# A change to a kernel

A Trainium2 kernel in raw Bass. Each change is traced through the code before it is run; then its result is given, and at the end why.

## The inputs

From the reference program:

~~~python
D_MODEL = 1024
BATCH = 1
SEQ = 512
DEPTH = 2
DEC_BATCH = 1
DEC_SEQ = 32
PAST_LEN = 256
CHUNK = 64
Q_BLOCK = 128
HEAD_DIM = 64
N_DIFF_HEADS = D_MODEL // 256
N_SB_HEADS = D_MODEL // 128
N_FOX_HEADS = D_MODEL // HEAD_DIM
DIFF_W = N_DIFF_HEADS * 2 * HEAD_DIM
SB_W = N_SB_HEADS * HEAD_DIM
FOX_W = N_FOX_HEADS * HEAD_DIM
ROPE_DIM = HEAD_DIM // 4
ROPE_THETA = 500000.0
N_EXPERTS = 16
N_GROUPS = 4
EXPERTS_PER_GROUP = N_EXPERTS // N_GROUPS
TOP_K = 2
D_EXPERT = D_MODEL // 2
N_EVEN = (DEPTH + 1) // 2
N_ODD = DEPTH // 2
FORGET_BIAS_INIT = 3.0
EPS = 1e-6
kernel_name = 'hybrid_stream_diff_sb_fox_moe_step'
_drawn_inputs = setup_inputs
def setup_inputs(seed: int = 0) -> dict:
    key = jax.random.key(seed)
    ks = iter(jax.random.split(key, 40))
    def nrm(shape, scale=1.0):
        return jax.random.normal(next(ks), shape, jnp.float32) * scale
    D = D_MODEL
    return {
        'x_prompt': nrm((BATCH, SEQ, D)),
        'x_sample': nrm((DEC_BATCH, DEC_SEQ, D)),
        'c_prompt': nrm((BATCH, D)),
        'c_sample': nrm((DEC_BATCH, D)),
        'cache_diff_k': nrm((N_EVEN, DEC_BATCH, PAST_LEN, N_DIFF_HEADS, 2 * HEAD_DIM)),
        'cache_diff_v': nrm((N_EVEN, DEC_BATCH, PAST_LEN, N_DIFF_HEADS, 2 * HEAD_DIM)),
        'cache_sb_k': nrm((N_EVEN, DEC_BATCH, PAST_LEN, N_SB_HEADS, HEAD_DIM)),
        'cache_sb_v': nrm((N_EVEN, DEC_BATCH, PAST_LEN, N_SB_HEADS, HEAD_DIM)),
        'cache_fox_k': nrm((N_ODD, DEC_BATCH, PAST_LEN, N_FOX_HEADS, HEAD_DIM)),
        'cache_fox_v': nrm((N_ODD, DEC_BATCH, PAST_LEN, N_FOX_HEADS, HEAD_DIM)),
        'cache_fox_logf': jax.nn.log_sigmoid(FORGET_BIAS_INIT + nrm((N_ODD, DEC_BATCH, PAST_LEN, N_FOX_HEADS))),
        'w_ada': nrm((DEPTH, D, 6 * D), 0.5 * D ** -0.5),
        'b_ada': nrm((DEPTH, 6 * D), 0.02),
        'norm_mix': 1.0 + nrm((DEPTH, D), 0.02),
        'norm_ffn': 1.0 + nrm((DEPTH, D), 0.02),
        'w_in_even': nrm((N_EVEN, D, 3 * DIFF_W + 3 * SB_W), D ** -0.5),
        'w_out_even': nrm((N_EVEN, DIFF_W + SB_W, D), (DIFF_W + SB_W) ** -0.5),
        'diff_lq1': nrm((N_EVEN, HEAD_DIM), 0.1),
        'diff_lk1': nrm((N_EVEN, HEAD_DIM), 0.1),
        'diff_lq2': nrm((N_EVEN, HEAD_DIM), 0.1),
        'diff_lk2': nrm((N_EVEN, HEAD_DIM), 0.1),
        'diff_subln': 1.0 + nrm((N_EVEN, 2 * HEAD_DIM), 0.02),
        'w_in_odd': nrm((N_ODD, D, 3 * FOX_W + N_FOX_HEADS), D ** -0.5),
        'b_forget': FORGET_BIAS_INIT + nrm((N_ODD, N_FOX_HEADS), 0.1),
        'w_out_odd': nrm((N_ODD, FOX_W, D), FOX_W ** -0.5),
        'w_router': nrm((D, N_EXPERTS), D ** -0.5),
        'b_router': nrm((N_EXPERTS,), 0.01),
        'w_gate': nrm((DEPTH, N_EXPERTS, D, D_EXPERT), D ** -0.5),
        'w_up': nrm((DEPTH, N_EXPERTS, D, D_EXPERT), D ** -0.5),
        'w_down': nrm((DEPTH, N_EXPERTS, D_EXPERT, D), D_EXPERT ** -0.5),
        'norm_final': 1.0 + nrm((D,), 0.02),
    }
def setup_inputs(seed=0):
    import zlib
    import numpy as np
    out = dict(_drawn_inputs(seed))
    spreads = {}
    factors = {}
    for name, (base, spread) in spreads.items():
        noise = np.random.default_rng([zlib.crc32(name.encode()), seed]).standard_normal(out[name].shape)
        drawn = base * np.exp(spread * noise) if base else spread * noise
        out[name] = __import__('jax').numpy.asarray(drawn.astype(out[name].dtype))
    for name, factor in factors.items():
        out[name] = (out[name] * factor).astype(out[name].dtype)
    return out
~~~

## The kernel

This version passes the check below. Parts that the changes do not touch are left out, as marked.

~~~python
from contextlib import ExitStack
import numpy as np
import concourse.bass as bass
from concourse import mybir
F32 = mybir.dt.float32
F32R = mybir.dt.float32r
BF16 = mybir.dt.bfloat16
I32 = mybir.dt.int32
ALU = mybir.AluOpType
ACT = mybir.ActivationFunctionType
X = mybir.AxisListType.X
P = 128
D = 1024
KD = D // P
# ... lines 15 to 23 left out
DE = D // 2
KE = DE // P
# ... lines 26 to 48 left out
def encoder_step(nc, a, out, rope_dram):
    ctx = ExitStack()
    with ctx:
        def sb(name, shape, dt=F32):
            return ctx.enter_context(nc.sbuf_tensor(name, shape, dt))
        def sems(prefix, *names):
            return {n: ctx.enter_context(nc.semaphore(f"{prefix}_{n}")) for n in names}
# ... lines 56 to 61 left out
        def r32(ap):
            return bass.AP(tensor=rounded[ap.tensor.name], offset=ap.offset, ap=ap.ap)
        def f32(ap):
            return r32(ap).bitcast(F32)
# ... lines 66 to 122 left out
        g = sems("g", "settled", "phase", "const", "load_x", "load_small", "load_rest", "load_rope", "pre_w", "setup")
        out_sems = sems("out", "kv0_0", "kv0_1", "kv1_0", "kv1_1", "y")
        phase_no = {"pe": 0, "act": 0, "dve": 0, "pool": 0}
        def phase_end(name, eng):
            phase_no[name] += 1
            eng.drain()
            eng.sem_inc(g["phase"], 1)
            eng.wait_ge(g["phase"], 4 * phase_no[name])
        def settle(eng):
            eng.sem_inc(g["settled"], 1)
# ... lines 133 to 223 left out
        AD = sems("ada", "w0", "w1", "bias", "mv", "part", "sum", "row", "stored", "mix", "ffn", "out")
# ... lines 225 to 250 left out
        def ada_copy(act, c, acc, pre=False):
            act.wait_ge(AD["mv"], 2 * c + 2)
            act.wait_ge(AD["sum"], c)
            act.activation(ada_part(pre), acc[:, :], ACT.Copy).then_inc(AD["part"], 1)
# ... lines 255 to 292 left out
        def ada_pe(pe):
            pe.sem_inc(AD["w0"], 48)
            pe.sem_inc(AD["w1"], 48)
# ... lines 296 to 309 left out
        def ada_act(act):
# ... lines 311 to 317 left out
            act.activation(r32(wf[:, 0, :]), wf[:, 1, :], ACT.Copy).then_inc(g["const"], 1)
            phase_end("act", act)
        def ada_dve(dve):
# ... lines 321 to 326 left out
            dve.tensor_tensor(r32(wf[:, 1, :]), wf[:, 1, :], f32(wf[:, 0, :]), ALU.subtract)
# ... lines 328 to 330 left out
        NORM = sems("norm", "square", "rstd", "scaled", "shifted", "tr", "ev_a", "ev_v", "self", "gain", "shift_v")
# ... lines 332 to 342 left out
        def norm_act(act, name):
# ... lines 344 to 346 left out
            def evacuate(t):
                if name.startswith("norm_mix"):
                    for u in (2 * t, 2 * t + 1):
                        act.wait_ge(s["tr"], 10 * o + u + 1)
                        act.activation(r32(part_of(hT, u)), bank_of(u), ACT.Copy).then_inc(s["ev_a"], 1)
                else:
                    act.wait_ge(s["tr"], 10 * o + 2 * t + 1)
                    act.activation(part_of(hT, 2 * t), bank_of(2 * t), ACT.Copy).then_inc(s["ev_a"], 1)
# ... lines 355 to 415 left out
        def evac(dve, name, t):
            s, o = NORM, NORM_NO[name]
            if name.startswith("norm_mix"):
                for u in (2 * t, 2 * t + 1):
                    dve.wait_ge(s["ev_a"], EV_A[o] + u + 1)
                    dve.tensor_tensor(r32(part_of(hT2, u)), bank_of(u), f32(part_of(hT, u)), ALU.subtract).then_inc(s["ev_v"], 1)
# ... lines 422 to 424 left out
        def norm_pool(pool, name):
            s, o = NORM, NORM_NO[name]
            if name.startswith("norm_mix"):
                for flat in (hT_flat, hT2_flat):
                    pool.tensor_copy(r32(flat[:, KD * TOK:HT_LEN]), ones[:, 0:P - DEC])
# ... lines 430 to 458 left out
        RT = sems("rt", "logits", "e", "turned", "self", "mask", "pos", "cnt", "rows", "near", "far", "map", "slots", "h")
# ... lines 460 to 471 left out
        def tile_cols(flat, k, t):
            c = TOK * k + P * t
            return r32(flat[:, c:c + P])
# ... lines 475 to 478 left out
        FU = sems("fu", "raw0", "raw1", "hi", "lo", "mm", "ev_a", "ev_v")
# ... lines 480 to 487 left out
        def fuse_load(sp, l, b):
            g_b = NB * l + b
            if b >= 1:
                sp.wait_ge(FU["lo"], 4 * g_b)
# ... lines 492 to 501 left out
        def fuse_high(act, l, b, q):
# ... lines 503 to 507 left out
            act.activation(r32(fu_hi[b % 2][:, c]), fu_raw[:, c], ACT.Copy).then_inc(FU["hi"], 1)
        def fuse_low(dve, l, b, q):
            dve.wait_ge(FU["hi"], 4 * (NB * l + b) + q + 1)
            c = slice(2 * BW * q, 2 * BW * (q + 1))
            dve.tensor_tensor(r32(fu_lo[b % 2][:, c]), fu_raw[:, c], f32(fu_hi[b % 2][:, c]), ALU.subtract).then_inc(FU["lo"], 1)
        def fuse_product(pe, l, n, k0, k1):
# ... lines 514 to 516 left out
            hi, lo = r32(by_row(fu_hi[b % 2])), r32(by_row(fu_lo[b % 2]))
            for k in range(k0, k1):
                if t == 0 and k % 2 == 0:
                    pe.wait_ge(FU["lo"], 4 * (NB * l + b) + k // 2 + 1)
                if k == 0 and n >= 2:
                    fuse_rows_out(pe, l, n - 2)
                last = split_product(bank[n % 2][:, 0:BW], tile_cols(hT_flat, k, t), tile_cols(hT2_flat, k, t),
                                     hi[:, k, :], lo[:, k, :], k == 0, k == KD - 1)
# ... lines 525 to 542 left out
        def fuse_rows_act(act, l, n):
            b, t = n // TILES, n % TILES
            if n < NB * TILES and t % 2 == 0:
                act.wait_ge(FU["mm"], UNITS * l + n + 1)
                fuse_rows_free(act, l, b)
                act.activation(fu_rows[b % 2][0:rows(t), t, :], bank[n % 2][0:rows(t), 0:BW], ACT.Copy).then_inc(FU["ev_a"], 1)
# ... lines 549 to 566 left out
        F0 = sems("f0", "past0", "past1", "lam", "rope_self", "roped", "tr", "tr_ev", "o_ev")
        DF = sems("df", "s", "m", "e", "self_v", "w", "pt", "pt_ev", "pv", "sq", "ss", "self_a", "rs", "normed")
        SB = sems("sb", "z", "self_a", "e", "sp", "r", "tri", "w", "pv")
# ... lines 570 to 868 left out
        def even_act(act):
# ... lines 870 to 879 left out
            def diff_turned(u):
# ... lines 881 to 885 left out
                if t < NT:
                    act.activation(f0_pt[0][:, 0:r * n], fx_bank(u, 0)[:, 0:r * n], ACT.Copy).then_inc(DF["pt_ev"], 1)
                else:
                    act.activation(f0_pt[0][:, 0:2 * r], fx_bank(u, 0)[:, 0:2 * r], ACT.Copy)
                    act.activation(f0_pt[0][0:DEC, 2 * r:3 * r], fx_bank(u, 0)[0:DEC, 2 * r:3 * r],
                                   ACT.Copy).then_inc(DF["pt_ev"], 1)
# ... lines 892 to 934 left out
            def q_out(i):
# ... lines 936 to 938 left out
                act.activation(f0_qT[:, 0:SEQ], fx_bank(TILES * i, 0)[:, :], ACT.Copy, scale=HD ** -0.5).then_inc(F0["tr_ev"], 1)
            def late_out(i):
                act.wait_ge(F0["tr"], 3 * i + 3)
                act.activation(f0_kT[:, SEQ:SEQ + PAST + DEC], bank[7][:, 0:PAST + DEC], ACT.Copy)
                act.activation(f0_qT[:, SEQ:TOK], bank[7][:, PAST + DEC:PAST + 2 * DEC], ACT.Copy,
# ... lines 944 to 1125 left out
        FG = sems("fg", "pe", "act", "dve", "self_a")
# ... lines 1127 to 1129 left out
        FX = sems("fx", "past0", "past1", "tr", "tr_ev", "s", "m", "e", "p", "pt", "pt_ev", "pv", "o_ev", "self_v")
# ... lines 1131 to 1182 left out
        def fox_pe(pe):
            for k in range(KD):
                w_hi, w_lo = (r32(wf[:, i, N_FOX * k:N_FOX * k + P]) for i in range(2))
                for acc, c0, c1 in ((bank[7], 0, SEQ), (bank[6], SEQ, TOK)):
                    r_hi, r_lo = r32(hT[:, k, c0:c1]), r32(hT2[:, k, c0:c1])
# ... lines 1188 to 1302 left out
        def fox_act(act):
# ... lines 1304 to 1313 left out
            def turned(u):
# ... lines 1315 to 1318 left out
                for h in range(2):
                    act.wait_ge(FX["pt"], 2 * u + h + 1)
                    if t < NT:
                        act.activation(fx_pt[h][:, 0:r * n], fx_bank(u, h)[:, 0:r * n], ACT.Copy).then_inc(FX["pt_ev"], 1)
                    else:
                        act.activation(fx_pt[h][:, 0:2 * r], fx_bank(u, h)[:, 0:2 * r], ACT.Copy)
                        act.activation(fx_pt[h][0:DEC, 2 * r:3 * r], fx_bank(u, h)[0:DEC, 2 * r:3 * r],
                                       ACT.Copy).then_inc(FX["pt_ev"], 1)
            def q_out(i):
# ... lines 1328 to 1330 left out
                act.activation(fx_qT[i % 2][:, 0:SEQ], fx_bank(TILES * i, 0)[:, :], ACT.Copy, scale=HD ** -0.5).then_inc(FX["tr_ev"], 1)
            def late_out(i):
                act.wait_ge(FX["tr"], 3 * i + 3)
                act.activation(fx_kT[i % 2][:, SEQ:SEQ + PAST + DEC], bank[7][:, 0:PAST + DEC], ACT.Copy)
                act.activation(fx_qT[i % 2][:, SEQ:TOK], bank[7][:, PAST + DEC:PAST + 2 * DEC], ACT.Copy,
# ... lines 1336 to 1347 left out
            act.activation(d3_b[32:32 + N_FOX, :], d2_b[0:N_FOX, :], ACT.Copy).then_inc(FG["act"], 1)
            act.wait_ge(FG["dve"], FG_DVE["rest"])
            act.activation(d3_b[64:64 + N_FOX, :], fg_res, ACT.Copy).then_inc(FG["act"], 1)
            fuse_rows_act(act, 1, 2)
            act.wait_ge(FG["pe"], FG_PE["turned"])
            act.activation(logf[:, 0:NT, :], bank[4][:, 0:NT * N_FOX].rearrange("p (t h) -> p t h", h=N_FOX), ACT.Copy)
            act.activation(logf[0:DEC, 6, :], bank[4][0:DEC, NT * N_FOX:TILES * N_FOX], ACT.Copy).then_inc(FG["act"], 1)
# ... lines 1355 to 1458 left out
        OUT = sems("outp", "w0", "w1", "hi", "lo", "mm", "ev", "add", "add_v")
# ... lines 1460 to 1474 left out
        def out_pe(pe, l):
            s = OUT
            for n in range(2):
                hi, lo = (r32(v.rearrange("p (k c) -> p k c", k=KD)) for v in (out_hi[n], ring[:, 1 - n, :]))
                for k in range(KD):
                    if k % 2 == 0:
                        pe.wait_ge(s["lo"], len(OUT_PIECES) * l + (k + 2 if n == 0 else 8 + k // 2 + 1))
                    for t in range(TILES):
                        u = TILES * n + t
                        if k == 0 and u >= 8:
                            pe.wait_ge(s["ev"], 10 * l + u - 7)
                        last = split_product(bank[u % 8][:, :], tile_cols(hT2_flat, k, t), tile_cols(hT_flat, k, t),
                                             hi[:, k, :], lo[:, k, :], k == 0, k == KD - 1)
                        if k == KD - 1:
                            last.then_inc(s["mm"], 1)
            phase_end("pe", pe)
        def kv_stored(eng, l):
            for n in range(2):
                eng.wait_ge(out_sems[f"kv{l}_{n}"], 16 * 2 * NB)
        def out_act(act, l):
            act.activation(r32(hT2_flat[:, KD * TOK:HT_LEN]), ones[:, 0:P - DEC], ACT.Copy)
            for n, hi, low, mix in OUT_PIECES:
                act.wait_ge(OUT[f"w{n}"], 16 * l + 16)
                if n == 1:
                    kv_stored(act, l)
                act.activation(r32(hi), mix, ACT.Copy).then_inc(OUT["hi"], 1)
            phase_end("act", act)
        def out_dve(dve, l):
            s = OUT
            for i, (n, hi, low, mix) in enumerate(OUT_PIECES):
                dve.wait_ge(s["hi"], len(OUT_PIECES) * l + i + 1)
                dve.tensor_tensor(r32(low), mix, f32(hi), ALU.subtract).then_inc(s["lo"], 1)
            kv_stored(dve, l)
            dve.wait_ge(AD["out"], 32 * (l + 1))
            for u in range(2 * TILES):
                n, t = u // TILES, u % TILES
                r = rows(t)
                dve.wait_ge(s["mm"], 10 * l + u + 1)
                if u - 2 in OUT_DVE:
                    dve.wait_ge(s["add_v"], len(OUT_DVE) * l + OUT_DVE.index(u - 2) + 1)
                if u >= 2 and u - 2 in OUT_POOL:
                    dve.wait_ge(s["add"], len(OUT_POOL) * l + OUT_POOL.index(u - 2) + 1)
                dve.tensor_tensor(o_tmp[0:r, u % 2, :], bank[u % 8][0:r, :], bc[0:r, G1, group(t), CB * n:CB * n + CB],
                                  ALU.mult).then_inc(s["ev"], 1)
                if u in OUT_DVE:
                    dve.wait_ge(s["ev"], 10 * l + u + 1)
                    out_add(dve, u).then_inc(s["add_v"], 1)
            phase_end("dve", dve)
        def out_add(eng, u):
            n, t = u // TILES, u % TILES
            r, c = rows(t), slice(CB * n, CB * n + CB)
            return eng.tensor_tensor(x[0:r, t, c], x[0:r, t, c], o_tmp[0:r, u % 2, :], ALU.add)
        OUT_DVE = (5, 7, 9)
        OUT_POOL = [u for u in range(2 * TILES) if u not in OUT_DVE]
        def out_pool(pool, l):
            for i, u in enumerate(OUT_POOL):
                pool.wait_ge(OUT["ev"], 10 * l + u + 1)
                out_add(pool, u).then_inc(OUT["add"], 1)
            phase_end("pool", pool)
        MO = sems("mo", "wg0", "wg1", "wu0", "wu1", "wd0", "wd1", "hi_g", "hi_u", "hi_d", "lo_g", "lo_u", "lo_d",
                  "lop_g", "lop_u", "lop_d", "x", "tx", "xh", "xl", "g", "sg", "u", "a", "at", "ah", "al", "d", "ev", "y", "now_tok", "now_out")
        m_x = arena[:, 0:1024]
        m_xh = arena[:, 1024:2048].rearrange("p (k c) -> p k c", k=KD)
        m_xl = arena[:, 2048:3072].rearrange("p (k c) -> p k c", k=KD)
        m_sg = arena[:, 3072:3584]
        m_a = arena[:, 3584:4096]
        m_ah = arena[:, 4096:4608].rearrange("p (k c) -> p k c", k=KE)
        m_al = arena[:, 4608:5120].rearrange("p (k c) -> p k c", k=KE)
        m_y = arena[:, 8192:9216]
# ... lines 1544 to 1549 stand in the diff
            i = {"first": 0, "last": 1, "end": 2, "last-1": 3}[which]
            return eng.value_load(n_items[0:1, i:i + 1], min_val=(0, 8, 9, 7)[i], max_val=2 * MAX_ITEMS)
        def first_item(eng, l):
# ... lines 1553 to 1567 stand in the diff
        e_rows = rt[0:NE, 3200:3200 + TOK]
        rt2 = arena[:, 10240:14336]
        slot_hot = rt2[:, 0:1280].rearrange("p (n s) -> p n s", s=P)
        item_ge = rt2[:, 1280:1540].rearrange("p (n i) -> p n i", i=MAX_ITEMS + 1)
        item_hot = rt2[:, 1540:1790].rearrange("p (n i) -> p n i", i=MAX_ITEMS)
        item_val = rt2[:, 1790:2290].rearrange("p (n i) -> p n i", i=2 * MAX_ITEMS)
        row_no, item_0, slot_no = rt2[:, 2290:2300], rt2[:, 2300:2326], rt2[:, 2326:2454]
        slot_of, slot_in, items_below = rt2[:, 2454:2464], rt2[:, 2464:2474], rt2[:, 2474:2484]
        row_of, unused, second = rt2[:, 2484:2509], rt2[:, 2509:2534], rt2[:, 2534:2559]
        assert MAX_ITEMS == 25
        def rv(i, n=TILES * NE):
            return rt[:, 96 * i:96 * i + n]
        def route_pe(pe, l):
            s = RT
            pe.wait_ge(s["e"], l + 1)
            for t in range(TILES):
                last = nc.tensor.transpose(bank[0][0:rows(t), NE * t:NE * t + NE], e_rows[:, cols(t)], ident[0:NE, 0:NE])
            last.then_inc(s["turned"], 1)
            pe.wait_ge(s["mask"], l + 1)
            nc.tensor.matmul(bank[1][:, 0:TILES * NE], before_b[:, :], mask_b[:, :], start=True, stop=False, skip_group_check=True)
            for e in range(TILES):
                m = mask_b[:, NE * e:NE * e + NE].unsqueeze(1).to_broadcast([P, TILES - e, NE])
                last = nc.tensor.matmul(bank[1][:, NE * (e + 1):NE * (TILES + 1)].rearrange("p (t e) -> p t e", e=NE),
                                        ones_b[:, :], m, start=False, stop=e == TILES - 1, skip_group_check=True)
            last.then_inc(s["pos"], 1)
            for c in range(2):
                pe.wait_ge(s[("near", "far")[c]], l + 1)
                for t in range(TILES):
                    r, ct = rows(t), TILES * c + t
                    last = nc.tensor.matmul(bank[2][:, 0:2 * MAX_ITEMS], slot_hot[0:r, ct, :], item_val[0:r, ct, :],
                                            start=ct == 0, stop=ct == 2 * TILES - 1)
            last.then_inc(s["map"], 1)
            phase_end("pe", pe)
        def route_act(act, l):
            s = RT
            act.preload_act_table_set("natural_log_exp_and_others")
            act.wait_ge(s["logits"], l + 1)
            act.activation(e_rows[:, 0:SEQ], bank[6][0:NE, :], ACT.Exp, scale=-1.0)
            act.activation(e_rows[:, SEQ:TOK], bank[7][0:NE, 0:DEC], ACT.Exp, scale=-1.0).then_inc(s["e"], 1)
            first = layer_first(act, l)
            split_high(act, "g", first, 0, 1, 2, 3)
            split_high(act, "u", first, 0, 1)
            phase_end("act", act)
        def route_pool(pool, l):
            s = RT
            pool.iota(rt[:, 2400:2416], pattern=[[-1, NE]], base=NE, channel_multiplier=0, allow_small_or_imprecise_dtypes=True)
            pool.iota(rt[:, 2416:2420], pattern=[[-1, NG]], base=NG, channel_multiplier=0, allow_small_or_imprecise_dtypes=True)
            pool.iota(rt[:, 2432:2432 + MAX_ITEMS], pattern=[[1, MAX_ITEMS]], base=0, channel_multiplier=0,
                      allow_small_or_imprecise_dtypes=True)
            pool.iota(rt[:, 2960:3040], pattern=[[0, NE], [P, TILES]], base=0, channel_multiplier=0,
                      allow_small_or_imprecise_dtypes=True)
            pool.iota(row_no.rearrange("p (c t) -> p c t", c=2), pattern=[[TOK, 2], [P, TILES]], base=1, channel_multiplier=1,
                      allow_small_or_imprecise_dtypes=True)
            pool.iota(item_0, pattern=[[P, MAX_ITEMS + 1]], base=0, channel_multiplier=0, allow_small_or_imprecise_dtypes=True)
# ... lines 1622 to 1630 left out
        def item_rows_in(pool, n, i):
            pool.tensor_copy(now_tok[:, :], slot_tok[:, bass.ds(i, 1)]).then_inc(MO["now_tok"], 1)
            pool.wait_ge(MO["now_tok"], n + 1)
            settle(pool)
            pool.indirect_dma_start(m_x, None, moe_in, bass.IndirectOffsetOnAxis(now_tok[:, :], 0),
                                    bounds_check=TOK - 1, oob_is_err=False).then_inc(MO["x"], 16)
        def item_rows_out(pool, n, i):
            pool.tensor_copy(now_out[:, :], slot_out[:, bass.ds(i, 1)]).then_inc(MO["now_out"], 1)
            pool.wait_ge(MO["now_out"], n + 1)
            settle(pool)
            pool.indirect_dma_start(moe_out, bass.IndirectOffsetOnAxis(now_out[:, :], 0), m_y, None,
                                    bounds_check=2 * TOK - 1, oob_is_err=False).then_inc(MO["y"], 16)
        def route_dve(dve, l):
# ... lines 1644 to 1694 left out
            lk.do(dve.tensor_tensor(above, cnt.unsqueeze(2).to_broadcast([P, NE, TILES]),
                                    rt[:, 2960:3040].rearrange("p (e j) -> p e j", j=TILES), ALU.is_gt))
            lk.do(dve.tensor_reduce(nt_, above, X, ALU.add))
            lk.do(dve.tensor_tensor_scan(end, ones[:, 0:NE], nt_, 0.0, ALU.mult, ALU.add))
            lk.do(dve.tensor_tensor(st, end, nt_, ALU.subtract))
            lk.do(dve.tensor_scalar(st, st, float(P), None, ALU.mult))
            lk.do(dve.tensor_copy(dst[:, 0:NT * NE], bank[1][:, 0:NT * NE]))
            lk.do(dve.memset(dst[:, NT * NE:TILES * NE], 0.0))
            lk.do(dve.tensor_copy(dst[0:DEC, NT * NE:TILES * NE], bank[1][0:DEC, NT * NE:TILES * NE]))
            lk.do(dve.tensor_tensor(T3(dst, NE), T3(dst, NE), bt(st, NE), ALU.add))
            for c, oh in enumerate((oh1, oh2)):
                lk.do(dve.tensor_tensor(tmp, dst, oh, ALU.mult))
                lk.do(dve.tensor_reduce(slot_of[:, TILES * c:TILES * (c + 1)], T3(tmp, NE), X, ALU.add))
            n = 2 * TILES
            wide = lambda v, k: v.unsqueeze(2).to_broadcast([P, n, k])
            lk.do(dve.tensor_tensor(item_ge, wide(slot_of, MAX_ITEMS + 1), item_0.unsqueeze(1).to_broadcast([P, n, MAX_ITEMS + 1]), ALU.is_ge))
            lk.step(dve.tensor_reduce(items_below, item_ge[:, :, 1:MAX_ITEMS + 1], X, ALU.add))
            lk.do(dve.tensor_tensor(item_hot, item_ge[:, :, 0:MAX_ITEMS], item_ge[:, :, 1:MAX_ITEMS + 1], ALU.subtract))
            lk.step(dve.scalar_tensor_tensor(out=slot_in, in0=items_below, scalar=-float(P), in1=slot_of, op0=ALU.mult, op1=ALU.add))
            lk.step(dve.tensor_tensor(item_val[:, :, 0:MAX_ITEMS], item_hot, wide(row_no, MAX_ITEMS), ALU.mult))
            lk.do(dve.tensor_tensor(item_val[:, :, MAX_ITEMS:2 * MAX_ITEMS], item_hot,
                                    wide(gates[:, :, :].rearrange("p c t -> p (c t)"), MAX_ITEMS), ALU.mult))
            for c in range(2):
                ct = slice(TILES * c, TILES * (c + 1))
                dve.tensor_tensor(slot_hot[:, ct, :], bt(slot_no, P), be(slot_in[:, ct], P), ALU.is_equal).then_inc(s[("near", "far")[c]], 1)
            dve.wait_ge(s["map"], l + 1)
            lk.step(dve.tensor_copy(slot_gate[:, :], bank[2][:, MAX_ITEMS:2 * MAX_ITEMS]))
            lk.do(dve.tensor_scalar(row_of, bank[2][:, 0:MAX_ITEMS], -1.0, None, ALU.add))
            lk.step(dve.tensor_scalar(unused, row_of, 0.0, 4.0 * TOK, ALU.is_lt, ALU.mult))
            lk.do(dve.tensor_scalar(second, row_of, float(TOK), -float(TOK), ALU.is_ge, ALU.mult))
            lk.do(dve.tensor_tensor(row_of, row_of, unused, ALU.add))
            lk.step(dve.tensor_copy(slot_out[:, :], row_of))
            lk.do(dve.scalar_tensor_tensor(out=slot_tok[:, :], in0=second, scalar=1.0, in1=row_of, op0=ALU.mult, op1=ALU.add))
            dve.drain().then_inc(s["slots"], 1)
            grid = rt[0:1, 2560:2560 + MAX_ITEMS * NE].rearrange("p (n e) -> p n e", e=NE)
            lk.do(dve.tensor_tensor(grid, item[0:1, :].unsqueeze(2).to_broadcast([1, MAX_ITEMS, NE]),
                                    end[0:1, :].unsqueeze(1).to_broadcast([1, MAX_ITEMS, NE]), ALU.is_ge))
            ie = rt[0:1, 2304:2304 + MAX_ITEMS]
            lk.do(dve.tensor_reduce(ie, grid, X, ALU.add))
            lk.do(dve.tensor_scalar(ie, ie, float(NE - 1), None, ALU.min))
            lk.do(dve.tensor_copy(item_expert[:, :], ie))
            lk.step(dve.tensor_copy(n_items[:, 0:1], total[:, :]))
            lk.step(dve.tensor_scalar(n_items[:, 1:2], end[0:1, NE - 1:NE], total[:, :], 1.0, ALU.add, ALU.subtract))
            lk.step(dve.tensor_tensor(n_items[:, 2:3], end[0:1, NE - 1:NE], total[:, :], ALU.add))
            lk.do(dve.tensor_scalar(n_items[:, 3:4], end[0:1, NE - 1:NE], total[:, :], 2.0, ALU.add, ALU.subtract))
            lk.do(dve.tensor_tensor(total[:, :], total[:, :], end[0:1, NE - 1:NE], ALU.add))
            if l == 0:
                lk.do(dve.tensor_copy(n_items[:, 4:5], total[:, :]))
            rt_self[0] += lk.n
            first = layer_first(dve, l)
            split_low(dve, "g", first, 0, 2, 3)
            split_low(dve, "u", first, 0)
            phase_end("dve", dve)
# ... lines 1748 to 1758 stand in the diff
                load(c, 0)
            o = NORM_NO[f"norm_ffn{l}"]
            sp.wait_ge(NORM["shifted"], 3 * o + 3)
            sp.wait_ge(NORM["shift_v"], 2 * o + 2)
            sp.dma_start(moe_in[0:SEQ, :].rearrange("(t p) d -> p t d", p=P), h_rows[:, 0:NT, :]).then_inc(RT["h"], 16)
            sp.dma_start(moe_in[SEQ:TOK, :], h_rows[0:DEC, NT, :]).then_inc(RT["h"], 16)
            sp.wait_ge(g["phase"], PH[f"route{l}"])
            first, last, end = first_item(sp, l), item_no(sp, "last"), item_no(sp, "end")
            def expert(n):
                i = nc.s_assert_within(n - first, 0, MAX_ITEMS - 1, skip_runtime_bounds_check_because="n is an item of this layer")
                return sp.value_load(item_expert[0:1, bass.ds(i, 1)], min_val=0, max_val=NE - 1)
            def turn(n, down):
                e = expert(n + 1)
                sp.wait_ge(s["g"], n + 1)
                load("g", e)
                sp.wait_ge(s["u"], n + 1)
                load("u", e)
                if down:
                    e = expert(n)
                    sp.wait_ge(s["d"], n)
                    load("d", e)
            turn(first, False)
# ... lines 1781 to 1788 stand in the diff
                    sp.dma_start(arena[:, 2 * D * t:2 * D * (t + 1)].rearrange("p (c d) -> p c d", c=2),
                                 moe_out.rearrange("(c n) d -> n c d", c=2)[P * t:P * (t + 1), :, :]).then_inc(CO[f"y{t}"], 32)
                else:
                    for c in range(2):
                        sp.dma_start(c_y[t][c][0:DEC, :], moe_out[TOK * c + SEQ:TOK * (c + 1), :]).then_inc(CO[f"y{t}"], 16)
        def moe_pe(pe, l):
            s = MO
            first, last = first_item(pe, l), item_no(pe, "last")
            def turn_rows(n):
                pe.wait_ge(s["x"], 16 * n + 16)
                settle(pe)
                xk = m_x.rearrange("p (j k) -> p k j", k=KD)
                for half in range(2):
                    for k in range(4):
                        last_ = nc.tensor.transpose(bank[half][:, P * k:P * k + P], xk[:, 4 * half + k, :], ident[:, :])
                    last_.then_inc(s["tx"], 1)
            def wait_piece(c, n, q):
                if q == 1:
                    pe.wait_ge(s[f"lop_{c}"], n if c == "d" else n + 1)
                else:
                    pe.wait_ge(s[f"lo_{c}"], 3 * n + (1, 0, 2, 3)[q])
            def gate_or_up(c, n):
                if c == "g":
                    pe.wait_ge(s["xh"], 2 * n + 2)
                    pe.wait_ge(s["xl"], 2 * n + 2)
                    pe.wait_ge(s["sg"], n)
                else:
                    pe.wait_ge(s["a"], n)
                acc = bank[2 if c == "g" else 3][:, :]
                hi, lo = (r32(v[c].rearrange("p (k c) -> p k c", k=KD)) for v in (m_high, m_low))
                for k in range(KD):
                    if k % 2 == 0:
                        wait_piece(c, n, k // 2)
                    last_ = split_product(acc, r32(m_xh[:, k, :]), r32(m_xl[:, k, :]), hi[:, k, :], lo[:, k, :],
                                          k == 0, k == KD - 1)
                last_.then_inc(s[c], 1)
            def turn_act(n):
                pe.wait_ge(s["a"], n + 1)
                settle(pe)
                ak = m_a.rearrange("p (j k) -> p k j", k=KE)
# ... lines 1829 to 1837 stand in the diff
                        c = slice(CB * h, CB * h + CB)
                        last_ = split_product(bank[4 + h][:, :], r32(m_ah[:, k, :]), r32(m_al[:, k, :]), hi[:, k, c],
                                              lo[:, k, c], k == 0, k == KE - 1)
                last_.then_inc(s["d"], 1)
            turn_rows(first)
            gate_or_up("g", first)
            turn_rows(first + 1)
            gate_or_up("u", first)
            turn_act(first)
            with pe.Fori(first + 1, last) as n:
                gate_or_up("g", n)
                turn_rows(n + 1)
                gate_or_up("u", n)
                down_before(n)
                turn_act(n)
            gate_or_up("g", last)
# ... lines 1854 to 1860 stand in the diff
            act.preload_act_table(ACT.Silu)
            first, last = first_item(act, l), item_no(act, "last")
            if l == 0:
                act.sem_inc(s["hi_d"], 4)
            def split(c, n, *pieces):
                split_high(act, c, n, *pieces)
            def rows_high(n):
                for half in range(2):
                    act.wait_ge(s["tx"], 2 * n + half + 1)
                    act.activation(r32(m_xh[:, 4 * half:4 * half + 4, :]),
                                   bank[half][:, :].rearrange("p (k c) -> p k c", k=4), ACT.Copy).then_inc(s["xh"], 1)
            def silu(n):
                act.wait_ge(s["g"], n + 1)
                act.wait_ge(s["a"], n)
                act.activation(m_sg, bank[2][:, :], ACT.Silu).then_inc(s["sg"], 1)
            def act_high_before(n):
                act.wait_ge(s["at"], n)
                act.activation(r32(m_ah), bank[6][:, :].rearrange("p (k c) -> p k c", k=KE), ACT.Copy).then_inc(s["ah"], 1)
            def results_before(n, stored):
                act.wait_ge(s["d"], n)
                if stored is not None:
                    act.wait_ge(s["y"], 16 * stored)
                i = nc.s_assert_within(n - 1 - first, 0, MAX_ITEMS - 1, skip_runtime_bounds_check_because="n - 1 is an item of this layer")
                for h in range(2):
                    act.activation(m_y[:, CB * h:CB * h + CB], bank[4 + h][:, :], ACT.Copy,
                                   scale=slot_gate[:, bass.ds(i, 1)]).then_inc(s["ev"], 1)
            rows_high(first)
            def turn(n, before, stored=None):
                if before:
                    act_high_before(n)
                split("u", n, 2, 3)
                silu(n)
                if before:
                    split("d", n, 0, 1, 2, 3)
                split("g", n + 1, 0, 1)
                act.wait_ge(s["u"], n + 1)
                rows_high(n + 1)
                split("g", n + 1, 2, 3)
                if before:
                    results_before(n, stored)
                split("u", n + 1, 0, 1)
            turn(first, False)
            turn(first + 1, True)
            last_1 = item_no(act, "last-1")
            with act.Fori(first + 1, last_1) as m:
                turn(m + 1, True, m)
            act_high_before(last)
# ... lines 1908 to 1916 stand in the diff
            s = MO
            first, last = first_item(dve, l), item_no(dve, "last")
            if l == 0:
                dve.sem_inc(s["lo_d"], 3)
            def split(c, n, *pieces):
                split_low(dve, c, n, *pieces)
            def rows_low(n):
                for half in range(2):
                    dve.wait_ge(s["xh"], 2 * n + half + 1)
                    k = slice(4 * half, 4 * half + 4)
                    dve.tensor_tensor(r32(m_xl[:, k, :]), bank[half][:, :].rearrange("p (k c) -> p k c", k=4),
                                      f32(m_xh[:, k, :]), ALU.subtract).then_inc(s["xl"], 1)
            def product(n):
                dve.wait_ge(s["u"], n + 1)
                dve.wait_ge(s["sg"], n + 1)
                dve.wait_ge(s["at"], n)
                dve.tensor_tensor(m_a, bank[3][:, :], m_sg, ALU.mult).then_inc(s["a"], 1)
            def act_low_before(n):
                dve.wait_ge(s["ah"], n)
                dve.tensor_tensor(r32(m_al), bank[6][:, :].rearrange("p (k c) -> p k c", k=KE), f32(m_ah),
                                  ALU.subtract).then_inc(s["al"], 1)
            rows_low(first)
            def turn(n, before):
                if before:
                    act_low_before(n)
                split("u", n, 2, 3)
                if before:
                    split("d", n, 0, 2, 3)
                split("g", n + 1, 0)
                rows_low(n + 1)
                product(n)
                split("g", n + 1, 2, 3)
                split("u", n + 1, 0)
            turn(first, False)
            with dve.Fori(first + 1, last) as n:
                turn(n, True)
            act_low_before(last)
# ... lines 1954 to 1968 stand in the diff
            def rows_in(n):
                pool.wait_ge(MO["tx"], 2 * n)
                item_rows_in(pool, n, item(n))
            def rows_out_before(n):
                pool.wait_ge(MO["ev"], 2 * n)
                item_rows_out(pool, n - 1, item(n - 1))
            def turn(n, more_rows):
                split("d", n)
                if more_rows:
                    rows_in(n + 2)
                split("g", n + 1)
                rows_out_before(n)
                split("u", n + 1)
            last_1 = item_no(pool, "last-1")
            split("g", first)
            rows_in(first + 1)
            split("u", first)
            split("g", first + 1)
            rows_in(first + 2)
            split("u", first + 1)
            with pool.Fori(first + 1, last_1) as n:
# ... lines 1990 to 1997 stand in the diff
        c_y = [[arena[:, D * (2 * t + c):D * (2 * t + c + 1)] for c in range(2)] for t in range(NT)]
        c_y.append([arena[:, 8192:9216], arena[:, 14336:15360]])
        CO_POOL = (1, 3)
        def combine_pool(pool, l):
            s = CO
            for i, t in enumerate(CO_POOL):
                pool.wait_ge(s["sum"], 2 * l + i + 1)
                pool.tensor_tensor(x[:, t, :], x[:, t, :], c_y[t][0], ALU.add)
            phase_end("pool", pool)
        def combine_act(act, l):
            phase_end("act", act)
        def combine_dve(dve, l):
            s = CO
            lk = Link(dve, s["self"], base=8 * l)
            for t in range(TILES):
                r = rows(t)
                y0, y1 = (v[0:r, :] for v in c_y[t])
                dve.wait_ge(s[f"y{t}"], 32 * (l + 1))
                lk.do(dve.tensor_tensor(y0, y0, y1, ALU.add))
                if t in CO_POOL:
                    dve.tensor_tensor(y0, y0, bc[0:r, G2, group(t), :], ALU.mult).then_inc(s["sum"], 1)
                else:
                    lk.do(dve.tensor_tensor(y0, y0, bc[0:r, G2, group(t), :], ALU.mult))
                    dve.tensor_tensor(x[0:r, t, :], x[0:r, t, :], y0, ALU.add).then_inc(s["acc"], 1)
            phase_end("dve", dve)
        nf = arena[:, 10240:11264]
        def final_act(act):
            act.preload_act_table_set("natural_log_exp_and_others")
            row_rstd(act, 4)
            phase_end("act", act)
        def final_dve(dve):
            dve.wait_ge(AD["mix"], 160 + 16)
            for t in range(TILES):
                r = rows(t)
                dve.wait_ge(NORM["rstd"], 4 * TILES + t + 1)
                dve.scalar_tensor_tensor(out=h_rows[0:r, t, :], in0=x[0:r, t, :], scalar=rstd[0:r, t:t + 1],
                                         in1=nf[0:r, :], op0=ALU.mult, op1=ALU.mult).then_inc(NORM["scaled"], 1)
            phase_end("dve", dve)
        def final_sync(sp):
            sp.wait_ge(g["phase"], PH["combine1"])
            sp.dma_start(nf, a["norm_final"].partition_broadcast(P)).then_inc(AD["mix"], 16)
            for t in range(TILES):
                sp.wait_ge(NORM["scaled"], 4 * TILES + t + 1)
                dst = out["y_prompt"][0, P * t:P * t + P, :] if t < NT else out["y_sample"][0]
                sp.dma_start(dst, h_rows[0:rows(t), t, :]).then_inc(out_sems["y"], 16)
            sp.wait_ge(out_sems["y"], 16 * (TILES + 2))
            kv_stored(sp, 0)
            kv_stored(sp, 1)
        @block.sync
        def _(sp):
            setup_sync(sp)
            ada_sync(sp)
            for l in range(2):
# ... lines 2051 to 2164 left out
~~~

## The check

Each version is built for the chip and then run in the instruction-level simulator with its race detector on. The run must end, and the outputs must be finite and agree with the reference within bounds. A version can fail by a data race, a semaphore race, a deadlock, NaN or inf, wrong values, a read of memory that it has not written, or a refusal by the build. The simulator fills memory that was never written with NaN and refuses most reads of bytes that still belong to an earlier tile. The race detector takes semaphore waits and drains, with what follows from them, as order. Queue order serves between TensorE's matmuls and transposes, except in the row-tile case below; on another engine it does not order a compute instruction's write after an earlier compute instruction's read, whatever the distance. It also counts as data races, when nothing orders them, two engines on one PSUM bank and 32-partition quadrant, reads included; two matmuls from different row tiles of one tiling mode into one bank and quadrant; and two Pool instructions in which different Q7 cores both read or both write the same 16 partitions, the cores being counted from each operand's start partition. A wait on an engine's compute instruction covers its earlier compute instructions. Most reads of SBUF or PSUM bytes last written under another tensor's name are refused, padding included.

## Change 1, to the kernel above

~~~diff
--- before.py
+++ after.py
@@ -1544,6 +1544,8 @@
         SLAB = KD * CB
         m_low = {"g": ring[:, 0, :], "u": ring[:, 1, :], "d": ring[:, 2, :]}
         m_high = {"g": hT_flat[:, 0:SLAB], "u": work[:, 0:SLAB], "d": arena[:, 10240:10240 + SLAB]}
+        def slab_of(c, last_down):
+            return "g" if last_down else c
         def piece(v, q):
             return v[:, SLAB // 4 * q:SLAB // 4 * (q + 1)]
         def item_no(eng, which):
@@ -1553,15 +1555,17 @@
             return 0 if l == 0 else item_no(eng, "first")
         def layer_first(eng, l):
             return 0 if l == 0 else eng.value_load(n_items[0:1, 4:5], min_val=9, max_val=MAX_ITEMS)
-        def split_high(act, c, n, *pieces):
+        def split_high(act, c, n, *pieces, last_down=False):
+            v = slab_of(c, last_down)
             for q in pieces:
                 if q in (0, 2):
                     act.wait_ge(MO[f"w{c}{q // 2}"], 16 * n if c == "d" else 16 * n + 16)
-                act.activation(r32(piece(m_high[c], q)), piece(m_low[c], q), ACT.Copy).then_inc(MO[f"hi_{c}"], 1)
-        def split_low(dve, c, n, *pieces):
+                act.activation(r32(piece(m_high[v], q)), piece(m_low[v], q), ACT.Copy).then_inc(MO[f"hi_{c}"], 1)
+        def split_low(dve, c, n, *pieces, last_down=False):
+            v = slab_of(c, last_down)
             for q in pieces:
                 dve.wait_ge(MO[f"hi_{c}"], 4 * n + q + 1)
-                dve.tensor_tensor(r32(piece(m_low[c], q)), piece(m_low[c], q), f32(piece(m_high[c], q)),
+                dve.tensor_tensor(r32(piece(m_low[v], q)), piece(m_low[v], q), f32(piece(m_high[v], q)),
                                   ALU.subtract).then_inc(MO[f"lo_{c}"], 1)
         rt_self = [0]
         rt = arena[:, 5120:9216]
@@ -1748,11 +1752,11 @@
         def moe_sync(sp, l):
             s = MO
             slabs = {"g": (a["w_gate"][l], KD), "u": (a["w_up"][l], KD), "d": (a["w_down"][l], KE)}
-            def load(c, e):
+            def load(c, e, last_down=False):
                 w, k = slabs[c]
                 w = w[bass.ds(e, 1), :, :].rearrange("a (p k) c -> p (a k) c", k=k)
                 for h in range(2):
-                    sp.dma_start(m_low[c][:, SLAB // 2 * h:SLAB // 2 * (h + 1)].rearrange("p (k c) -> p k c", k=k // 2),
+                    sp.dma_start(m_low[slab_of(c, last_down)][:, SLAB // 2 * h:SLAB // 2 * (h + 1)].rearrange("p (k c) -> p k c", k=k // 2),
                                  w[:, k // 2 * h:k // 2 * (h + 1), :]).then_inc(s[f"w{c}{h}"], 16)
             sp.wait_ge(g["phase"], PH[f"out{l}"])
             for c in "gud":
@@ -1781,8 +1785,8 @@
             with sp.Fori(first + 1, last) as n:
                 turn(n, True)
             e = expert(last)
-            sp.wait_ge(s["d"], last)
-            load("d", e)
+            sp.wait_ge(s["g"], last + 1)
+            load("d", e, last_down=True)
             sp.wait_ge(s["y"], 16 * end)
             for t in range(TILES):
                 if t < NT:
@@ -1829,9 +1833,9 @@
                 for k in range(KE):
                     last_ = nc.tensor.transpose(bank[6][:, P * k:P * k + P], ak[:, k, :], ident[:, :])
                 last_.then_inc(s["at"], 1)
-            def down_before(n):
+            def down_before(n, last_down=False):
                 pe.wait_ge(s["al"], n)
-                hi, lo = (r32(v["d"].rearrange("p (k c) -> p k c", k=KE)) for v in (m_high, m_low))
+                hi, lo = (r32(v[slab_of("d", last_down)].rearrange("p (k c) -> p k c", k=KE)) for v in (m_high, m_low))
                 for k in range(KE):
                     wait_piece("d", n, k)
                     for h in range(2):
@@ -1854,7 +1858,7 @@
             gate_or_up("u", last)
             down_before(last)
             turn_act(last)
-            down_before(last + 1)
+            down_before(last + 1, last_down=True)
             phase_end("pe", pe)
         def moe_act(act, l):
             s = MO
@@ -1908,9 +1912,9 @@
             split("u", last, 2, 3)
             silu(last)
             split("d", last, 0, 1, 2, 3)
+            split_high(act, "d", last + 1, 0, 1, 2, 3, last_down=True)
             results_before(last, last_1)
             act_high_before(last + 1)
-            split("d", last + 1, 0, 1, 2, 3)
             results_before(last + 1, last)
             phase_end("act", act)
         def moe_dve(dve, l):
@@ -1954,15 +1958,16 @@
             split("u", last, 2, 3)
             split("d", last, 0, 2, 3)
             product(last)
+            split_low(dve, "d", last + 1, 0, 2, 3, last_down=True)
             act_low_before(last + 1)
-            split("d", last + 1, 0, 2, 3)
             phase_end("dve", dve)
         def moe_pool(pool, l):
             first, last = first_item(pool, l), item_no(pool, "last")
-            def split(c, n):
+            def split(c, n, last_down=False):
+                v = slab_of(c, last_down)
                 pool.wait_ge(MO[f"hi_{c}"], 4 * n + 2)
                 settle(pool)
-                pool.tensor_tensor(r32(piece(m_low[c], 1)), piece(m_low[c], 1), f32(piece(m_high[c], 1)),
+                pool.tensor_tensor(r32(piece(m_low[v], 1)), piece(m_low[v], 1), f32(piece(m_high[v], 1)),
                                    ALU.subtract).then_inc(MO[f"lop_{c}"], 1)
             def item(n):
                 return nc.s_assert_within(n - first, 0, MAX_ITEMS - 1, skip_runtime_bounds_check_because="n is an item of this layer")
@@ -1990,8 +1995,8 @@
                 turn(n, True)
             turn(last_1, False)
             split("d", last)
+            split("d", last + 1, last_down=True)
             rows_out_before(last)
-            split("d", last + 1)
             rows_out_before(last + 1)
             phase_end("pool", pool)
         CO = sems("co", "y0", "y1", "y2", "y3", "y4", "self", "acc", "sum")
~~~

### Trace

1. The hunks in order:
   - `slab_of` maps the last down projection to `"g"`: `ring[:, 0, :]` (low) and `hT_flat[:, 0:SLAB]` (high), in place of `ring[:, 2, :]` and `arena[:, 10240:...]`.
   - `split_high` and `split_low` gain `last_down`. The slab changes, while the semaphores stay `w_d0/1`, `hi_d` and `lo_d`.
   - `load` in `moe_sync` gains the same flag; its DMAs still increment `w_d0` and `w_d1`.
   - The last load waits for `s["g"] >= last + 1` instead of `s["d"] >= last`.
   - `down_before(last + 1)` on PE reads the g slabs; banks 4 and 5 are unchanged.
   - ACT moves the split of `last + 1` ahead of `results_before(last, last_1)` and `act_high_before(last + 1)`.
   - DVE moves its split ahead of `act_low_before(last + 1)`.
   - Pool moves its split ahead of `rows_out_before(last)`; `lop_d` is unchanged.

2. Shapes. `SLAB = KD * CB`, and PE views the g slabs with `k=KE`. With KD = 8 and an output chunk of 512 columns (two chunks cover D), SLAB is 4096 = 4 x 1024, so the view has 1024 columns per k. The d slab already had size SLAB, so pieces and halves match. Nothing is allocated, and both tensors were already used through `r32`. This closes.

3. Is the g slab free when the last load lands? `gate_or_up("g", n)` ends in `last_.then_inc(s[c], 1)`, so `s["g"] >= last + 1` means the gate product of item `last` is complete. That product waited for `lo_g` up to 3·last+3 and `lop_g` up to last+1, so all DVE and Pool work on ring slab 0 is done, and ACT's reads precede DVE's through `hi_g`. No gate load follows: `turn(n)` loads gate weights for `n + 1` only up to `last`. The low slab is free.

4. Is `hT_flat` free when ACT writes the high part? ACT waits for `w_d` at 16·(last+1), and the load behind that count is issued after PE finished reading `hT_flat`. If the wait means what it counts, the write is ordered. That condition depends on the w_d semaphores, which step 6 examines.

5. Is there a cycle in the new order? ACT's split of last+1 needs the last load, which needs g(last). PE reaches g(last) once the loop ends, without anything later from ACT. `down_before(last)` needs `al` and the pieces of split d(last), which ACT, DVE and Pool all emit before the moved split. `results_before(last, last_1)` then gets `d >= last`. On DVE, `product(last)` still precedes the moved split, and PE's `turn_act(last)` follows from it. Pool's delayed `rows_out_before(last)` waits for `ev` and needs no later Pool result. No deadlock appears.

6. Do the increments of `w_d0` stay unambiguous? Example with first = 0, last = 12.
   - `load(c, 0)` fills d for item 0: w_d0 reaches 16.
   - `turn(n, True)` loads d for item n after `sp.wait_ge(s["d"], n)`. For n = 5, count 5 means the down product of item 4 is complete; it consumed load 4, so load 4 has landed before load 5 is issued. One load per semaphore is in flight.
   - `turn(11, True)` waits for `d >= 11`, then issues load 11, bringing w_d0 from 176 to 192.
   - Previously the final load waited for `d >= 12`, so item 11's down product had consumed load 11.
   - Now the final load waits only for `g >= 13` and also increments w_d0, toward 208.

   Question: does `g >= 13` imply that load 11 has landed?

7. What g(12) depends on, from the printed lines:
   - `gate_or_up("g", 12)` waits for `xh`, `xl` 26, `sg` 12 and the g pieces. In SP's `turn(11, True)`, the gate load for item 12 is issued before the down load of item 11, so its arrival says nothing of load 11.
   - On PE, the loop's last trip n = 11 runs `down_before(11)`, which consumes load 10.
   - ACT first waits for load 11 in `split("d", last, 0, 1, 2, 3)`, that is `w_d0 >= 16·12 = 192`. This stands after `silu(last)`, which itself waits for `g >= 13`. DVE and Pool reach item 11's down pieces only through `hi_d` after that.

   So no consumer of load 11 precedes g(12). SP's own order does not help either: the Trainium skill's page "DMA: Bandwidth & Descriptors" says completion is not FIFO per issuing engine, and that two in-flight DMAs sharing a semaphore let a wait pass before the first has fully landed.

8. Consequence. At ACT's wait for 192, w_d0 starts at 176. Load 11 can supply 16, and so can load 12, partly or wholly: eight engine increments from each also make 192. Both loads may be outstanding, since load 11 is issued after down(10) on PE and only a transpose group and the gate product separate that from g(12). The same holds for `w_d1`. The wait can thus be met by different increments. ACT could then read `ring[:, 2, :]` before load 11 has landed, a data race following from the same missing order.

9. Remaining places. `hi_d`, `lo_d` and `lop_d` are each incremented by one engine in an unchanged sequence: item last-1 before item last. `wait_piece("d", last + 1, k)` asks for the same numbers as before. The layer end still passes `phase_end`, which orders these slabs against later users. The operands are ordinary SBUF accesses for ACT, DVE and Pool, written before being read.

10. Weighing: slab reuse, engine order and shapes hold. The fault is that the final down load shares `w_d0/w_d1` with the previous one and no longer waits for its consumption. The missing order is there on every schedule, and its first symptom is the ambiguous wait; the unordered slab read follows it. A semaphore race is forecast, with a data race as the next most likely report.

Verdict before the run: it fails with a semaphore race (chance of passing: 7 in 100).

### Result

The version failed with a semaphore race.

~~~text
SemaphoreRace: Activation (I-7822) waits for semaphore $213 mo_wd0 >= 272, which can be met by SP (I-378) (incremented it to 272) and also by SP (I-406) (incremented it to 288): on hardware the wait may pass after either.
~~~

## Trying a fix

Steps 6 to 8 found it: Activation's `16 * n` wait on `mo_wd0` is 272, so `last` is 17. SP's I-378 is the loop's final down load; I-406, reaching 288, is the moved one. SP must see 272 on both `wd` semaphores before issuing it.

~~~diff
--- before.py
+++ after.py
@@ -1787,4 +1787,6 @@
             e = expert(last)
             sp.wait_ge(s["g"], last + 1)
+            for h in range(2):
+                sp.wait_ge(s[f"wd{h}"], 16 * last)
             load("d", e, last_down=True)
             sp.wait_ge(s["y"], 16 * end)
~~~

The two waits place the last load's increments after those that Activation's wait at `16 * last` counts, so only the earlier load can meet it, for `wd0` and `wd1` alike. SP waits only for DMAs it already issued, so no cycle arises, and `g` still allows the load before `down_before(last)`. The remaining risk is a left-out user of `ring[:, 0, :]` or `hT_flat` late in the phase; the printed users are ordered. Chance of passing: 88 in 100.

The patched version passed the check.

The run confirms that SP's waits at `16 * last` cure the fault in the simulator; the patched version was not run on a chip. The message named `mo_wd0` only, and the `wd1` wait, needed by the same lines, was not tested alone. Given up is the overlap of the last two down loads; the g slabs and the earlier split stay.

## Why change 1 failed

The rule: an increment that a `wait_ge` did not count is safe when ordered after that wait or after the increments it counted; here neither held. Before the change, `sp.wait_ge(s["d"], last)` gave both, since the consumer of the earlier load begins with that wait. The Trainium skill's page "DMA: Bandwidth & Descriptors" reports stale reads where loads in flight share a semaphore, so a chip can read unlanded weights; not run for this kernel.

The trace in hindsight. Steps 6 to 8 decided it, and their example with `last` = 12 has the pattern of the message. Step 4 let the order on `hT_flat` rest on the `wd` semaphores; it need not, since ACT's earlier `silu(last)` itself waits for `g >= last + 1`. The data race of step 8 was not reported. The patched version keeps the g slabs and the new ACT, DVE and Pool order, so steps 3 and 5 are settled for the check. `CB` in step 2 was inferred from two chunks covering D.

To carry over. When a DMA load is issued earlier by swapping the wait before it, check whether the new wait still implies that the previous load on the same semaphore has landed, or that the wait counting it has passed; if neither, and that wait does not also count the moved load, it can be met by either load.
